# A change to a kernel

A Trainium2 kernel in raw Bass. Each change is traced through the code before it is run; then its result is given, and at the end why.

## The inputs

From the reference program:

~~~python
D_MODEL = 1024
BATCH = 1
SEQ = 256
DEPTH = 2
HEAD_DIM = 64
N_HEADS = D_MODEL // HEAD_DIM
ATTN_WIDTH = N_HEADS * HEAD_DIM
ATTN_SCALE = HEAD_DIM ** -0.5
N_MIXERS = 4
Q_BLOCK = 128
ROW_CHUNK = 128
REL_BUCKETS = 32
REL_MAX_DIST = 2048
DILATED_PAIRS = ((128, 1), (512, 4), (2048, 16))
SB_CLIP = 60.0
NSA_KV_HEADS = 4
NSA_GROUP = N_HEADS // NSA_KV_HEADS
NSA_KV_WIDTH = NSA_KV_HEADS * HEAD_DIM
NSA_CMP_LEN = 32
NSA_CMP_STRIDE = 16
NSA_CMP_HIDDEN = 256
NSA_SEL_BLOCK = 64
NSA_TOP_N = 16
NSA_WINDOW = 512
MOBA_BLOCK = 256
MOBA_TOP_K = 3
N_EXPERTS = 16
N_GROUPS = 4
EXPERTS_PER_GROUP = N_EXPERTS // N_GROUPS
MOE_TOP_K = 2
D_EXPERT = 256
MOE_BLOCK = 256
DEEPNORM_ALPHA = (2 * DEPTH) ** 0.25
DEEPNORM_BETA = (8 * DEPTH) ** -0.25
LN_EPS = 1e-5
NEG_INF = -1e30
FORCED_SCORE = 1e9
GROUP_HEADS = 4
GROUP_WIDTH = D_MODEL // N_GROUPS
HEAD_DIM_2 = GROUP_WIDTH // GROUP_HEADS
MIX_WIDTH = N_GROUPS * GROUP_WIDTH
CONV_WIDTH = 3
RWKV_DECAY_RANK = 64
RET_CHUNK = 128
def setup_inputs(seed=0):
    out = dict(first_inputs(seed))
    for name, value in second_inputs(seed + 1).items():
        if name != "x":
            out[name + "_2"] = value
    return out
def setup_inputs(seed=0):
    import zlib
    import numpy as np
    out = dict(_drawn_inputs(seed))
    spreads = {}
    factors = {'ffn1_norm_2': 3.624,
     'rwkv_w2_f_2': 8.0,
     'rwkv_w2_b_2': 8.0,
     'rwkv_a0_f_2': 4.785,
     'rwkv_a0_b_2': 4.973,
     'rwkv_a2_f_2': 4.368,
     'rwkv_a2_b_2': 4.38,
     'rwkv_k_k_2': 21.942,
     'rwkv_k_a_2': 5.891,
     'rwkv_lnx_g_2': 8.0,
     'rwkv_lnx_b_2': 30.454,
     'ret_gn_g_2': 7.527,
     'mla_q_a_norm_2': 8.0,
     'mla_kv_a_norm_2': 8.0,
     'ffn2_norm_2': 5.382,
     'final_norm_2': 8.29}
    for name, (base, spread) in spreads.items():
        noise = np.random.default_rng([zlib.crc32(name.encode()), seed]).standard_normal(out[name].shape)
        drawn = base * np.exp(spread * noise) if base else spread * noise
        out[name] = jnp.asarray(drawn.astype(out[name].dtype))
    for name, factor in factors.items():
        out[name] = (out[name] * factor).astype(out[name].dtype)
    return out
~~~

## The kernel

This version passes the check below. Parts that the changes do not touch are left out, as marked.

~~~python
from contextlib import ExitStack
import concourse.bass as bass
import numpy as np
from concourse import mybir
F32 = mybir.dt.float32
F32R = mybir.dt.float32r
I32 = mybir.dt.int32
U32 = mybir.dt.uint32
ALU = mybir.AluOpType
ACT = mybir.ActivationFunctionType
AX_X = mybir.AxisListType.X
P = 128
SEQ = 256
TILES = SEQ // P
D = 1024
KC = D // P
HD = 64
HEADS = 16
PAIRS = HEADS // 2
GROUPS = 3
DILATION = (1, 4, 16)
SPAN = (128, 512, 2048)
BUCKETS, BUCKET_DIST = 32, 2048
EXPERTS, EXPERT_FF = 16, 256
MOE_CHUNKS = EXPERTS * EXPERT_FF // P
FF_CHUNKS = 2816 // P
DEPTH = 2
ALPHA = (2 * DEPTH) ** 0.25
UNIT = 3 * KC * P
SLOTS = 4
NEG = -1e30
SB_CLIP = 60.0
CH = 64
MIX_HEADS = 4
U_CHUNKS = 30
# ... lines 36 to 39 left out
N_VEC = 54
W_W2, W_A2, W_G2, W_QB, W_KB, W_VB = 0, 256, 512, 768, 768 + 3 * 512, 768 + 3 * 512 + 256
N_SMALL = W_VB + 256
def bucket(dist):
    n = np.maximum(dist, 0)
    exact = BUCKETS // 2
    logf = np.log(np.maximum(n, 1).astype(np.float32) / np.float32(exact)) / np.float32(
        np.log(BUCKET_DIST / exact))
    large = np.minimum(exact + (logf * np.float32(BUCKETS - exact)).astype(np.int32), BUCKETS - 1)
    return np.where(n < exact, n, large)
def constants():
    r, c = np.arange(P)[:, None], np.arange(P)[None, :]
    out = {"ident": (r == c) * 1.0, "flip": (r + c == P - 1) * 1.0}
    def turn(half, lo, hi):
        m = np.zeros((P, P))
        for t in range(lo, hi):
            j = (t - lo) % (2 * half)
            if j < half:
                m[t + half, t] = -1.0
            else:
                m[t - half, t] = 1.0
        return m
# ... lines 62 to 79 left out
    out["keep"] = np.tile(np.concatenate([t % CH != 0, t % CH != CH - 1])[None] * 1.0, (P, 1))
    inv_r = 10000.0 ** (-(np.arange(32, dtype=np.float32)) / np.float32(32))
    inv_m = 10000.0 ** (-(np.arange(16, dtype=np.float32)) / np.float32(16))
    out["inv"] = np.stack([np.tile(inv_r.astype(np.float32), 4), np.tile(inv_m.astype(np.float32), 8)], 1)
    out["eps"] = np.tile(np.array([[1e-5, 1e-6, 64e-5, 1.0, 0.0]]), (P, 1))
# ... lines 85 to 96 left out
    out["before"] = np.tile(lower4.reshape(1, 16), (P, 1))
    return {k: np.ascontiguousarray(v, np.float32) for k, v in out.items()}
CONST_ORDER = ["ident", "flip", "turn_ret", "turn_mla", "ones_head", "ones", "sb_mask", "decay", "tri",
               "levels", "keep", "inv", "eps", "before"]
EARLY_ORDER = ["hot", "pick"]
def layout(inputs):
    f = {k: np.asarray(v) for k, v in inputs.items()}
    def rows(w):
        return w.reshape(-1, P, w.shape[-1]).transpose(1, 0, 2)
    def glu(gate, up, down):
        n = gate.shape[1] // P
        g = gate.reshape(KC, P, n, P).transpose(2, 1, 0, 3).reshape(n, P, -1)
        u = up.reshape(KC, P, n, P).transpose(2, 1, 0, 3).reshape(n, P, -1)
        return np.concatenate([g, u, down.reshape(n, P, D)], 2)
# ... lines 111 to 164 left out
    def __init__(self):
        self.count = [0] * SLOTS
        self.silent = [0] * SLOTS
        self.next = 0
        self.units = 0
    def take(self, n, parts=True):
        out = []
        self.units += n if parts else 0
        for _ in range(n):
            out.append((self.next, self.count[self.next]))
            self.count[self.next] += 1
            self.next = (self.next + 1) % SLOTS
        return out
    def skip(self, slots, turns):
        for s in slots:
            self.count[s] += turns
def build_kernel(nc, d, out):
    ctx = ExitStack()
    consts = constants()
    with ctx:
        def sb(name, shape, dt=F32):
            return ctx.enter_context(nc.sbuf_tensor(name, shape, dt))
        def sem(name):
            return ctx.enter_context(nc.semaphore(name))
        base = nc.sbuf_base + -nc.sbuf_base % 32
        def place(name, at, shape, dt=F32):
            return nc.alloc_sbuf_tensor_at(name, shape, dt, offset=base + 4 * at)
        n_tab = sum(consts[k].shape[1] for k in CONST_ORDER)
        plan, at = {}, 0
        for name, size in (("x", TILES * D), ("xT_hi", KC * SEQ), ("xT_lo", KC * SEQ), ("oT", KC * SEQ),
                           ("ring", SLOTS * UNIT), ("small", N_SMALL), ("rowv", 2 * D), ("zero", 256), ("stat", 32),
                           ("lead", 8), ("PC", 16), ("om", 8), ("scratch", 22016), ("vec", DEPTH * N_VEC + 4),
                           ("tab", n_tab)):
            plan[name] = at
            at += size
        x = place("x_rows", plan["x"], [P, TILES, D])
        xT_hi = place("xT_hi", plan["xT_hi"], [P, KC, SEQ], F32R)
        xT_lo = place("xT_lo", plan["xT_lo"], [P, KC, SEQ], F32R)
        oT = place("oT", plan["oT"], [P, KC, SEQ])
        ring = place("ring", plan["ring"], [P, SLOTS, UNIT])
        ring_lo = place("ring_lo", plan["ring"], [P, SLOTS, UNIT], F32R)
        ring_hi = place("ring_hi", plan["scratch"] + 8192, [P, SLOTS, UNIT], F32R)
        tab = place("tab_sb", plan["tab"], [P, n_tab])
        small = place("small", plan["small"], [P, N_SMALL])
        early = place("early", plan["small"], [P, N_SMALL])
        vec = place("vec", plan["vec"], [P, DEPTH, N_VEC])
        rowv = place("rowv", plan["rowv"], [P, 2, D])
        stat = place("stat", plan["stat"], [P, TILES, 16])
        lead = place("lead", plan["lead"], [P, TILES, 4])
        zero = place("zero", plan["zero"], [P, 512], mybir.dt.bfloat16)
        scratch = place("scratch", plan["scratch"], [P, 22016])
        psum = ctx.enter_context(nc.psum_tensor("psum", [P, 8, 512], F32))
        rel_dram = nc.dram_tensor("rel_dram", [HEADS, GROUPS * 3 * P], F32, kind="Internal").ap()
        at, T = 0, {}
        for k in CONST_ORDER:
            T[k] = tab[:, at:at + consts[k].shape[1]]
            at += consts[k].shape[1]
        eps = {k: T["eps"][:, i:i + 1] for i, k in enumerate(("ln", "rms", "gn", "one", "zero"))}
        def carve(at, *shape):
            size = int(np.prod(shape))
            v = scratch[:, at:at + size]
            names = "abcd"[:len(shape)]
            if len(shape) == 1:
                return v
            return v.rearrange(f"p ({' '.join(names)}) -> p {' '.join(names)}",
                               **{n: s for n, s in zip(names[1:], shape[1:])})
        glu_s = carve(0, SLOTS, SEQ)
        glu_t = carve(1024, SLOTS, SEQ)
        glu_hi = place("glu_hi", plan["scratch"] + 2048, [P, SLOTS, SEQ], F32R)
        glu_lo = place("glu_lo", plan["scratch"] + 3072, [P, SLOTS, SEQ], F32R)
        hn = carve(4096, TILES, D)
        route_w = carve(4096, EXPERTS, SEQ)
        pick = early[:, 0:2048].rearrange("p (e n) -> p e n", e=EXPERTS)
        router_w = early[:, 2048:2176].rearrange("p (k e) -> p k e", k=KC)
        router_b = early[:, 2176:2192]
        rt = carve(0, 1024)
        hot = carve(19712, GROUPS * 3 * P)
        rel_tab = carve(20864, HEADS)
        rel_rows = carve(17408, GROUPS * 3 * P)
        xTr_hi = place("xTr_hi", plan["scratch"] + 5376, [P, KC, SEQ], F32R)
        xTr_lo = place("xTr_lo", plan["rowv"], [P, KC, SEQ], F32R)
        qk_sb = carve(0, 2, GROUPS, 2 * SEQ)
        v_sb = carve(3072, 2, GROUPS, TILES * P)
        bias_sb = carve(4608, 2, 2, GROUPS * SEQ)
        probs = carve(17408, 2, GROUPS * 3 * P)
        probsT = carve(19712, 2, GROUPS * 3 * P)
        soft = carve(7680, 4, 4)
        sb_qk = carve(0, 2, 2 * SEQ)
        sb_v = carve(1024, 2, SEQ)
        sb_z = carve(1536, 2, 3 * P)
        sb_a2 = (carve(2304, 2, 3 * P), carve(7424, 2, 3 * P))
        sb_p = carve(3072, 2, 3 * P)
        sb_r = carve(3840, 2, 3 * P)
        sb_aT = carve(4608, 2, 3 * P)
        ring_full = [sem(f"ring_full{i}") for i in range(SLOTS)]
        ring_free = [sem(f"ring_free{i}") for i in range(SLOTS)]
        x_loaded, ident_loaded, tables_loaded = sem("x_loaded"), sem("ident_loaded"), sem("tables_loaded")
        early_loaded, router_loaded = sem("early_loaded"), sem("router_loaded")
        rel_ready, rel_copied, rel_stored = sem("rel_ready"), sem("rel_copied"), sem("rel_stored")
        bias_full = [sem("bias_full0"), sem("bias_full1")]
        rowv_full, rowv_used = sem("rowv_full"), sem("rowv_used")
        acc_ready = sem("acc_ready")
        acc_used = sem("acc_used")
        var_ready, dev_ready = sem("var_ready"), sem("dev_ready")
        rows_ready = sem("rows_ready")
        turned, turned_used = sem("turned"), sem("turned_used")
        high_ready, low_ready = sem("high_ready"), sem("low_ready")
        o_high, o_low = sem("o_high"), sem("o_low")
        turned_high = sem("turned_high")
        gate_up, silu_ready, hidden_ready = sem("gate_up"), sem("silu_ready"), sem("hidden_ready")
        logits_ready, router_sig = sem("logits_ready"), sem("router_sig")
        gates_ready, gatesT_ready, gatesT_copied = sem("gates_ready"), sem("gatesT_ready"), sem("gatesT_copied")
        spread_ready, spread_copied = sem("spread_ready"), sem("spread_copied")
        qk_ready, qk_copied = sem("qk_ready"), sem("qk_copied")
        v_ready, v_copied = sem("v_ready"), sem("v_copied")
        scores_ready, max_ready, exp_ready = sem("scores_ready"), sem("max_ready"), sem("exp_ready")
        probs_ready, probsT_ready, probsT_copied = sem("probs_ready"), sem("probsT_ready"), sem("probsT_copied")
        o_ready, o_copied = sem("o_ready"), sem("o_copied")
        sb_qk_ready, sb_qk_copied = sem("sb_qk_ready"), sem("sb_qk_copied")
        sb_v_ready, sb_v_copied = sem("sb_v_ready"), sem("sb_v_copied")
        sb_scores, sb_clipped, sb_exp1, sb_soft = sem("sb_scores"), sem("sb_clipped"), sem("sb_exp1"), sem("sb_soft")
        sb_minus, sb_exp2, sb_att = sem("sb_minus"), sem("sb_exp2"), sem("sb_att")
        sb_aT_ready, sb_aT_copied = sem("sb_aT_ready"), sem("sb_aT_copied")
        sb_o_ready, sb_o_copied = sem("sb_o_ready"), sem("sb_o_copied")
        vec_loaded = sem("vec_loaded")
        dumped, zero_ready = sem("dumped"), sem("zero_ready")
        stored = sem("stored")
        acc = psum[:, 4:8, :].rearrange("p (t n) c -> p t (n c)", t=TILES)
        def load_units(sp, units, n, floats):
            r = sync_ring
            turns = n // SLOTS
            first = r.next
            lanes = [(first + k) % SLOTS for k in range(SLOTS)]
            def load(k, s, value, src):
                if not isinstance(value, int) or value > 0:
                    sp.wait_ge(ring_free[s], value)
                sp.dma_start(ring[:, s, 0:floats], src).then_inc(ring_full[s], 16)
# ... lines 302 to 331 left out
        sync_ring, pe_ring, act_ring, dve_ring = Ring(), Ring(), Ring(), Ring()
        def products(dst, w_hi, w_lo, m_hi, m_lo, start, stop, **kw):
            nc.tensor.matmul(dst, w_hi, m_hi, start=start, stop=False, **kw)
            nc.tensor.matmul(dst, w_hi, m_lo, start=False, stop=False, **kw)
            return nc.tensor.matmul(dst, w_lo, m_hi, start=False, stop=stop, **kw)
        def act_split(j, i=0, floats=UNIT):
            s = (act_ring.next + j) % SLOTS
            nc.scalar.wait_ge(ring_full[s], i * 16 + 16 * (act_ring.count[s] + j // SLOTS + 1))
            nc.scalar.copy(ring_hi[:, s, 0:floats], ring[:, s, 0:floats]).then_inc(high_ready, 1)
        def dve_split(j, i=0, floats=UNIT):
            s = (dve_ring.next + j) % SLOTS
            nc.vector.wait_ge(high_ready, i * SLOTS + (dve_ring.units + j + 1))
            nc.vector.tensor_tensor(ring_lo[:, s, 0:floats], ring[:, s, 0:floats],
                                    ring_hi[:, s, 0:floats].bitcast(F32), ALU.subtract).then_inc(low_ready, 1)
        def act_ahead():
            act_split(0)
            act_split(1)
        n_norm = [0, 0, 0, 0]
        class Uses:
            def __init__(self):
                self.acc = self.var = self.dev = self.rows = self.turned = self.rowv = self.o = 0
        pe_u, dve_u, act_u = Uses(), Uses(), Uses()
        def dve_add():
            nc.vector.wait_ge(acc_ready, dve_u.acc + 1)
            dve_u.acc += 1
            for t in range(TILES):
                nc.vector.tensor_tensor(x[:, t, :], x[:, t, :], acc[:, t, :], ALU.add).then_inc(acc_used, 1)
        def dve_norm(update, ln=False, rms=False, gain=None, turn=True, flip=False):
# ... lines 360 to 408 left out
            for side in range(2 if flip else 1):
                x_hi, x_lo = ((xT_hi, xT_lo), (xTr_hi, xTr_lo))[side]
                for b in range(4):
                    u.turned += 1
# ... lines 413 to 422 left out
        def act_norm(ln=False, rms=False, gain=None, turn=True, flip=False):
# ... lines 424 to 441 left out
            for side in range((2 if flip else 1) if turn else 0):
                x_hi = (xT_hi, xTr_hi)[side]
                for b in range(4):
                    u.turned += 1
                    nc.scalar.wait_ge(turned, u.turned)
                    if gain is None:
                        last = nc.scalar.copy(x_hi[:, 2 * b:2 * b + 2, :].rearrange("p c n -> p (c n)"), psum[:, b, :])
                    else:
                        for c in range(2):
                            last = nc.scalar.activation(x_hi[:, 2 * b + c, :], psum[:, b, c * SEQ:(c + 1) * SEQ],
                                                        ACT.Copy, scale=gain[:, 2 * b + c:2 * b + c + 1])
                    last.then_inc(turned_high, 1)
        def pe_warm(n, bank):
            for _ in range(n):
                nc.tensor.matmul(psum[:, bank, :], zero[:, 0:P], zero[:, 0:512], start=True, stop=True)
        def pe_turn(rows, flip=False, counted=True, warm=0):
            u = pe_u
# ... lines 459 to 478 left out
        def pe_project(ready, value):
            nc.tensor.wait_ge(ready, value)
            for u, (s, _) in enumerate(pe_ring.take(4)):
# ... lines 482 to 485 left out
                for c in range(2):
                    k = 2 * u + c
                    for t in range(TILES):
                        tok = slice(t * P, (t + 1) * P)
                        for n in range(2):
                            cols = slice(c * D + n * 512, c * D + (n + 1) * 512)
                            last = products(psum[:, 4 + 2 * t + n, :], xT_hi[:, k, tok], xT_lo[:, k, tok],
                                            ring_hi[:, s, cols], ring_lo[:, s, cols],
                                            start=(k == 0), stop=(k == KC - 1))
                last.then_inc(ring_free[s], 1)
            pe_u.o += 4
            end_project()
        def pe_project_some(slots, units, first=True, last_units=True, ready=None, value=0):
            for u in units:
# ... lines 500 to 513 left out
                last.then_inc(ring_free[s], 1)
        def end_project(bank=0):
            nc.tensor.matmul(psum[0:1, bank, 0:1], zero[:, 0:1], zero[:, 0:1], start=True, stop=True)\
              .then_inc(acc_ready, 1)
            pe_u.acc += 1
        def act_output(u, ready, value):
            nc.scalar.wait_ge(ready, value)
            nc.scalar.copy(xT_hi[:, 2 * u:2 * u + 2, :], oT[:, 2 * u:2 * u + 2, :]).then_inc(o_high, 1)
            act_u.o += 1
        def dve_output(u):
            dve_u.o += 1
            nc.vector.wait_ge(o_high, dve_u.o)
            nc.vector.tensor_tensor(xT_lo[:, 2 * u:2 * u + 2, :], oT[:, 2 * u:2 * u + 2, :],
                                    xT_hi[:, 2 * u:2 * u + 2, :].bitcast(F32), ALU.subtract).then_inc(o_low, 1)
        glu_done = {"pe": 0, "act": 0, "dve": 0}
        def steps(engine, n, body):
            turns, rest = divmod(n, SLOTS)
            with engine.Fori(0, turns) as i:
                for j in range(SLOTS):
                    body(i, j)
            for j in range(rest):
                body(0, turns * SLOTS + j)
        def pe_glu(chunks):
            base, s0, units = glu_done["pe"], pe_ring.next, pe_ring.units
            def gates(i, j):
                s = (s0 + j) % SLOTS
                nc.tensor.wait_ge(low_ready, i * SLOTS + (units + j + 1))
                for part in range(2):
                    for k in range(KC):
                        cols = slice(part * D + k * P, part * D + (k + 1) * P)
                        last = products(psum[:, j % SLOTS, part * SEQ:(part + 1) * SEQ],
                                        ring_hi[:, s, cols], ring_lo[:, s, cols], xT_hi[:, k, :], xT_lo[:, k, :],
                                        start=(k == 0), stop=(k == KC - 1))
                last.then_inc(gate_up, 1)
            def down(i, j):
                s = (s0 + j) % SLOTS
                nc.tensor.wait_ge(hidden_ready, i * SLOTS + (base + j + 1))
                for t in range(TILES):
                    tok = slice(t * P, (t + 1) * P)
                    for h in range(2):
                        cols = slice(2 * D + h * 512, 2 * D + (h + 1) * 512)
                        last = products(psum[:, 4 + 2 * t + h, :], glu_hi[:, j % SLOTS, tok], glu_lo[:, j % SLOTS, tok],
                                        ring_hi[:, s, cols], ring_lo[:, s, cols],
                                        start=False, stop=False, skip_group_check=True)
                last.then_inc(ring_free[s], 1)
            def step(i, j):
                gates(i, j + 1)
                down(i, j)
            if pe_u.acc:
                nc.tensor.wait_ge(acc_used, 2 * pe_u.acc)
            for b in range(4):
                nc.tensor.matmul(psum[:, 4 + b, :], zero[:, 0:P], zero[:, 0:512], start=True, stop=False)
            gates(0, 0)
            steps(nc.tensor, chunks - 1, step)
            down(0, chunks - 1)
            for b in range(4):
                last = nc.tensor.matmul(psum[:, 4 + b, :], zero[:, 0:P], zero[:, 0:512], start=False, stop=True)
            last.then_inc(acc_ready, 1)
            pe_ring.take(chunks)
            pe_u.acc += 1
            glu_done["pe"] += chunks
        def act_glu(chunks, more=True):
            base = glu_done["act"]
            def silu(i, j):
                b = j % SLOTS
                nc.scalar.wait_ge(gate_up, i * SLOTS + (base + j + 1))
                nc.scalar.activation(glu_s[:, b, :], psum[:, b, 0:SEQ], ACT.Silu).then_inc(silu_ready, 1)
            def step(i, j):
                silu(i, j)
                act_split(j + 2, i)
            steps(nc.scalar, chunks - 2, step)
            silu(0, chunks - 2)
            act_ring.take(chunks)
            if more:
                act_split(0)
            silu(0, chunks - 1)
            if more:
                act_split(1)
            glu_done["act"] += chunks
        def dve_glu(chunks, weighted, more=True):
            base, v = glu_done["dve"], nc.vector
            def hidden(i, j):
                b = j % SLOTS
                v.wait_ge(silu_ready, i * SLOTS + (base + j + 1))
                v.tensor_tensor(glu_t[:, b, :], psum[:, b, SEQ:2 * SEQ], glu_s[:, b, :], ALU.mult)
                v.drain()
                if weighted:
                    w = route_w[:, bass.ds(i * (SLOTS // 2) + j // 2, 1), :].rearrange("p o n -> p (o n)")
                    v.tensor_tensor(glu_t[:, b, :], glu_t[:, b, :], w, ALU.mult)
                    v.drain()
                v.tensor_copy(glu_hi[:, b, :], glu_t[:, b, :])
                v.drain()
                v.tensor_tensor(glu_lo[:, b, :], glu_t[:, b, :], glu_hi[:, b, :].bitcast(F32), ALU.subtract)\
                 .then_inc(hidden_ready, 1)
            def step(i, j):
                hidden(i, j)
                dve_split(j + 2, i)
            steps(v, chunks - 2, step)
            hidden(0, chunks - 2)
            dve_ring.take(chunks)
            if more:
                dve_split(0)
            hidden(0, chunks - 1)
            if more:
                dve_split(1)
            glu_done["dve"] += chunks
        R = lambda at, *shape: rt[:, at:at + int(np.prod(shape))].rearrange(
            "p (" + " ".join("abcd"[:len(shape)]) + ") -> p " + " ".join("abcd"[:len(shape)]),
            **{n: s for n, s in zip("bcd"[:len(shape) - 1], shape[1:])}) if len(shape) > 1 else rt[:, at:at + shape[0]]
# ... lines 623 to 636 left out
        def pe_router(l):
# ... lines 638 to 640 left out
            for t in range(TILES):
                for k in range(KC):
                    if t == 0 and k == 0:
                        nc.tensor.wait_ge(turned_used, pe_u.turned)
                    for part, half in enumerate((xT_hi, xT_lo)):
                        last = nc.tensor.matmul(psum[:, 0, t * EXPERTS:(t + 1) * EXPERTS],
                                                half[:, k, t * P:(t + 1) * P].bitcast(F32), router_w[:, k, :],
                                                start=(k == 0 and part == 0), stop=(k == KC - 1 and part == 1))
            last.then_inc(logits_ready, 1)
            pe_warm(24, 3)
# ... lines 651 to 663 left out
        def act_router(l):
            nc.scalar.wait_ge(logits_ready, l + 1)
            nc.scalar.activation(score, psum[:, 0, 0:TILES * EXPERTS].rearrange("p (t e) -> p t e", t=TILES),
                                 ACT.Sigmoid).then_inc(router_sig, 1)
# ... lines 668 to 725 left out
        def width(t):
            return P * (t + 1)
        def pe_rel_bias():
            nc.tensor.wait_ge(early_loaded, 48)
            nc.tensor.wait_ge(zero_ready, 1)
            for g in range(GROUPS):
                last = nc.tensor.matmul(psum[0:HEADS, 4 + g, 0:3 * P], rel_tab[0:BUCKETS + 1, :],
                                        hot[0:BUCKETS + 1, g * 3 * P:(g + 1) * 3 * P], start=True, stop=True)
            last.then_inc(rel_ready, 1)
        def pe_dilated():
            pe = nc.tensor
            def project_qk(p, g, par, turn):
                pe.wait_ge(low_ready, 3 * p + (3 * turn + g + 1))
                if not (isinstance(p, int) and p == 0 and g == 0):
                    pe.wait_ge(qk_copied, 3 * p + g)
                for part in range(2):
                    for k in range(KC):
                        cols = slice(k * 384 + part * P, k * 384 + (part + 1) * P)
                        last = products(psum[:, 0, part * SEQ:(part + 1) * SEQ], ring_hi[:, g, cols],
                                        ring_lo[:, g, cols], xT_hi[:, k, :], xT_lo[:, k, :],
                                        start=(k == 0), stop=(k == KC - 1))
                last.then_inc(qk_ready, 1)
            def project_v(p, g, par):
                if not (isinstance(p, int) and p == 0 and g == 0):
                    pe.wait_ge(v_copied, 3 * p + g)
                for t in range(TILES):
                    for k in range(KC):
                        tok, cols = slice(t * P, (t + 1) * P), slice(k * 384 + 2 * P, k * 384 + 3 * P)
                        last = products(psum[:, 1, tok], xT_hi[:, k, tok], xT_lo[:, k, tok],
                                        ring_hi[:, g, cols], ring_lo[:, g, cols],
                                        start=(k == 0), stop=(k == KC - 1))
                last.then_inc(v_ready, 1)
            def scores(p, u, par):
                a, t = divmod(u, 2)
                if u == 0:
                    pe.wait_ge(qk_copied, 3 * p + 3)
                if u >= 2 or not isinstance(p, int) or p:
                    pe.wait_ge(max_ready, 4 * p + u - 1)
                for g in range(GROUPS):
                    dst = psum[:, 4, g * P:(g + 1) * P] if t == 0 else psum[:, 2 + g // 2, g % 2 * SEQ:(g % 2 + 1) * SEQ]
                    last = pe.matmul(dst, qk_sb[a * HD:(a + 1) * HD, par, g, t * P:(t + 1) * P],
                                     qk_sb[a * HD:(a + 1) * HD, par, g, SEQ:SEQ + width(t)], start=True, stop=True)
                last.then_inc(scores_ready, 1)
            def turn_probs(p, u, par):
                a, t = divmod(u, 2)
                pe.wait_ge(probs_ready, 4 * p + u + 1)
                for b in range(GROUPS * (t + 1)):
                    last = pe.transpose(psum[:, 5 + b // 4, b % 4 * P:(b % 4 + 1) * P],
                                        probs[:, a, (3 * t + b) * P:(3 * t + b + 1) * P], T["ident"])
                last.then_inc(probsT_ready, 1)
# ... lines 776 to 791 left out
            def body(p, par, more):
                qk = lambda g: more and project_qk(p + 1, g, 1 - par, 0)
                vv = lambda g: more and project_v(p + 1, g, 1 - par)
                scores(p, 0, par); scores(p, 1, par); qk(0)
                turn_probs(p, 0, par); scores(p, 2, par); vv(0)
                weigh(p, 0, par); turn_probs(p, 1, par); qk(1)
                scores(p, 3, par); weigh(p, 1, par); turn_probs(p, 2, par); vv(1)
                weigh(p, 2, par); qk(2)
                turn_probs(p, 3, par); vv(2); weigh(p, 3, par)
# ... lines 801 to 816 left out
        def loop_pairs(engine, body):
            body(0, 0, True, True)
            body(1, 1, True, True)
            with engine.Fori(1, PAIRS // 2 - 1) as i:
                body(i * 2, 0, True, True)
                body(i * 2 + 1, 1, True, True)
            body(PAIRS - 2, 0, True, False)
            body(PAIRS - 1, 1, False, False)
        def unit_cols(t):
            return slice(3 * P * t, 3 * P * t + GROUPS * width(t))
        def dve_dilated():
            v = nc.vector
            def take_v(p, g, par):
                v.wait_ge(v_ready, 3 * p + g + 1)
                v.tensor_copy(v_sb[:, par, g, :], psum[:, 1, 0:SEQ]).then_inc(v_copied, 1)
# ... lines 832 to 849 left out
            def normalise(p, u, par):
                a, t = divmod(u, 2)
                v.wait_ge(exp_ready, 4 * p + u + 1)
                v.reciprocal(soft[:, u, 3:4], soft[:, u, 2:3])
                v.drain()
                v.tensor_scalar(probs[:, a, unit_cols(t)], probs[:, a, unit_cols(t)], soft[:, u, 3:4], None,
                                ALU.mult).then_inc(probs_ready, 1)
            def split(p, g):
                v.wait_ge(high_ready, 3 * p + (g + 1))
                v.tensor_tensor(ring_lo[:, g, :], ring[:, g, :], ring_hi[:, g, :].bitcast(F32), ALU.subtract)\
                 .then_inc(low_ready, 1)
            def body(p, par, more, more2):
# ... lines 862 to 889 left out
        def bias_count(p, par):
            if isinstance(p, int):
                return 32 * (p // 2 + 1)
            return p * 16 + (32 if par == 0 else 16)
        def act_dilated():
            act = nc.scalar
            def take_qk(p, g, par):
                act.wait_ge(qk_ready, 3 * p + g + 1)
                act.copy(qk_sb[:, par, g, 0:SEQ].rearrange("p (t n) -> p t n", t=TILES),
                         psum[:, 0, 0:SEQ].rearrange("p (t n) -> p t n", t=TILES)[:, :, ::-1])
                act.copy(qk_sb[:, par, g, SEQ:2 * SEQ], psum[:, 0, SEQ:2 * SEQ]).then_inc(qk_copied, 1)
            def exps(p, u, par):
                a, t = divmod(u, 2)
                act.wait_ge(max_ready, 4 * p + u + 1)
                act.activation(probs[:, a, unit_cols(t)], probs[:, a, unit_cols(t)], ACT.Exp,
                               bias=soft[:, u, 1:2], accum_out=soft[:, u, 2:3]).then_inc(exp_ready, 1)
            def take_probs(p, u, par):
                a, t = divmod(u, 2)
                act.wait_ge(probsT_ready, 4 * p + u + 1)
                src = psum[:, 5:7, :].rearrange("p b c -> p (b c)")[:, 0:GROUPS * width(t)]
                act.copy(probsT[:, a, unit_cols(t)], src).then_inc(probsT_copied, 1)
            def split(p, g):
                act.wait_ge(ring_full[g], 16 * p + 16)
                act.copy(ring_hi[:, g, :], ring[:, g, :]).then_inc(high_ready, 1)
            def body(p, par, more, more2):
                qk = lambda g: more and take_qk(p + 1, g, 1 - par)
                exps(p, 0, par); exps(p, 1, par); more and split(p + 1, 1); qk(0)
                take_probs(p, 0, par); exps(p, 2, par); take_probs(p, 1, par); more and split(p + 1, 2); qk(1)
                take_probs(p, 2, par); exps(p, 3, par); more2 and split(p + 2, 0); qk(2)
                if not more:
                    act_split(0, floats=2 * D)
                    act_output(0, v_copied, GROUPS * PAIRS)
                take_probs(p, 3, par)
# ... lines 923 to 934 left out
        def pool_rows(n, rows=2):
            if n:
                nc.gpsimd.wait_ge(rowv_used, n)
            nc.gpsimd.dma_start(rowv[:, 0:rows, :], d["row_vectors"][2 * n:2 * n + rows].partition_broadcast(P))\
                .then_inc(rowv_full, 16)
# ... lines 940 to 942 left out
            def load(p, par):
                for a in range(2):
                    src = bass.AP(tensor=rel_dram.tensor, offset=p * (2 * GROUPS * 3 * P) + a * GROUPS * 3 * P,
                                  ap=[[1, P], [3 * P, GROUPS], [1, SEQ]])
                    pool.dma_start(bias_sb[:, par, a, :].rearrange("p (g c) -> p g c", g=GROUPS), src)\
                        .then_inc(bias_full[par], 16)
# ... lines 949 to 954 left out
        def pe_sticks():
# ... lines 956 to 958 left out
            def project_qk(p):
                s, _ = slots[p % SLOTS]
                pe.wait_ge(low_ready, units + p + 1)
                if not (isinstance(p, int) and p == 0):
                    pe.wait_ge(sb_qk_copied, p)
                for part, (hi, lo) in enumerate(((xT_hi, xT_lo), (xTr_hi, xTr_lo))):
                    for k in range(KC):
                        cols = slice(k * 384 + part * P, k * 384 + (part + 1) * P)
                        last = products(psum[:, 0, part * SEQ:(part + 1) * SEQ], ring_hi[:, s, cols],
                                        ring_lo[:, s, cols], hi[:, k, :], lo[:, k, :],
                                        start=(k == 0), stop=(k == KC - 1))
                last.then_inc(sb_qk_ready, 1)
            def project_v(p):
                s, _ = slots[p % SLOTS]
                if not (isinstance(p, int) and p == 0):
                    pe.wait_ge(sb_v_copied, p)
                for t in range(TILES):
                    for k in range(KC):
                        tok, cols = slice(t * P, (t + 1) * P), slice(k * 384 + 2 * P, k * 384 + 3 * P)
                        last = products(psum[:, 1, tok], xTr_hi[:, k, tok], xTr_lo[:, k, tok],
                                        ring_hi[:, s, cols], ring_lo[:, s, cols],
                                        start=(k == 0), stop=(k == KC - 1))
                last.then_inc(sb_v_ready, 1)
            def scores(p, a):
                par = p % 2
                if a == 0:
                    pe.wait_ge(sb_qk_copied, p + 1)
                q, k = sb_qk[a * HD:(a + 1) * HD, par, 0:SEQ], sb_qk[a * HD:(a + 1) * HD, par, SEQ:2 * SEQ]
                if p:
                    pe.wait_ge(sb_clipped, p * 2 + a - 1)
                first = pe.matmul(psum[:, 2 + a, 0:P], q[:, 0:P], k[:, P:SEQ], start=True, stop=True)
                if a == 0:
                    first.then_inc(ring_free[slots[p % SLOTS][0]], 1)
                pe.matmul(psum[:, 2 + a, P:3 * P], q[:, P:SEQ], k, start=True, stop=True).then_inc(sb_scores, 1)
            def turn_att(p, a):
                pe.wait_ge(sb_att, p * 2 + (a + 1))
                for b in range(3):
                    last = pe.transpose(psum[:, 4 + a, b * P:(b + 1) * P], sb_a2[p % 2][:, a, b * P:(b + 1) * P], T["ident"])
                last.then_inc(sb_aT_ready, 1)
# ... lines 998 to 1028 left out
            def take_v(p, par):
                v.wait_ge(sb_v_ready, p + 1)
                v.tensor_copy(sb_v[:, par, :], psum[:, 1, 0:SEQ]).then_inc(sb_v_copied, 1)
            def clip(p, a):
                v.wait_ge(sb_scores, p * 2 + (a + 1))
                z, sb_a = sb_z[:, a, :], sb_a2[p % 2]
                v.tensor_scalar(z, psum[:, 2 + a, 0:3 * P], 0.125, SB_CLIP, ALU.mult, ALU.min)
                v.drain()
                v.tensor_scalar(z, z, -SB_CLIP, None, ALU.max)
                v.drain()
                v.scalar_tensor_tensor(out=sb_a[:, a, :], in0=z, scalar=-1.0, in1=z, op0=ALU.mult, op1=ALU.min)\
                 .then_inc(sb_clipped, 1)
            mask = T["sb_mask"].unsqueeze(1).broadcast_to([P, 2, P])
            def own(buf, a):
                return buf[:, a, 0:2 * P].rearrange("p (b c) -> p b c", b=2)
            def suffix(p, a):
                v.wait_ge(sb_exp1, p * 2 + (a + 1))
                v.scalar_tensor_tensor(out=sb_p[:, a, :], in0=sb_z[:, a, :], scalar=0.0, in1=sb_a2[p % 2][:, a, :],
                                       op0=ALU.max, op1=ALU.add)
                v.drain()
                v.tensor_tensor(own(sb_p, a), own(sb_p, a), mask, ALU.mult)
                v.drain()
                v.tensor_tensor_scan(sb_r[:, a, 0:P], T["ones"][:, 0:P], sb_p[:, a, 0:P], 0.0, ALU.mult, ALU.add)
                v.tensor_tensor_scan(sb_r[:, a, P:3 * P], T["ones"], sb_p[:, a, P:3 * P], 0.0, ALU.mult, ALU.add)
                v.drain()
                v.tensor_tensor(sb_p[:, a, :], sb_z[:, a, :], sb_r[:, a, :], ALU.subtract).then_inc(sb_minus, 1)
            def strict(p, a):
                v.wait_ge(sb_exp2, p * 2 + (a + 1))
                att = own(sb_a2[p % 2], a)
                v.tensor_tensor(att, att, mask, ALU.mult).then_inc(sb_att, 1)
            def chain(p, low=None):
                clip(p, 0); clip(p, 1)
                if low is not None:
                    split(low)
                suffix(p, 0); suffix(p, 1); strict(p, 0); strict(p, 1)
            def split(u):
                dve_split(u, floats=UNIT if u < PAIRS else 2 * D)
# ... lines 1066 to 1082 left out
        def act_sticks():
            act = nc.scalar
            def take_qk(p, par):
                act.wait_ge(sb_qk_ready, p + 1)
                act.copy(sb_qk[:, par, :], psum[:, 0, :]).then_inc(sb_qk_copied, 1)
            def logs(p):
                for func, bias in ((ACT.Exp, eps["zero"]), (ACT.Ln, eps["one"])):
                    for a in range(2):
                        if func == ACT.Exp:
                            act.wait_ge(sb_clipped, p * 2 + (a + 1))
                        z = sb_a2[p % 2][:, a, :]
                        last = act.activation(z, z, func, bias=bias)
                        if func == ACT.Ln:
                            last.then_inc(sb_exp1, 1)
                    act.drain()
            def weights(p):
                for a in range(2):
                    act.wait_ge(sb_minus, p * 2 + (a + 1))
                    act.activation(sb_a2[p % 2][:, a, :], sb_p[:, a, :], ACT.Exp).then_inc(sb_exp2, 1)
            def split(u):
                act_split(u, floats=UNIT if u < PAIRS else 2 * D)
# ... lines 1104 to 1109 left out
            for p in range(PAIRS):
                if p + 1 < PAIRS:
                    logs(p + 1)
                for a in range(2):
                    act.wait_ge(sb_aT_ready, p * 2 + (a + 1))
                    act.copy(sb_aT[:, a, :], psum[:, 4 + a, 0:3 * P]).then_inc(sb_aT_copied, 1)
                if p + 1 < PAIRS:
                    weights(p + 1)
# ... lines 1118 to 1151 left out
        rw_T, rw_TT = carve(0, 16, P), carve(2048, 16, P)
        xT = place("xT_free", plan["xT_hi"], [P, KC, SEQ])
        rw_Y = xT[:].rearrange("p k n -> p (k n)").rearrange("p (i n) -> p i n", i=16)
        rw_BK = xT[:].rearrange("p k n -> p (k n)").rearrange("p (d t w n) -> p d t w n", d=4, t=TILES, w=2)
# ... lines 1156 to 1162 left out
        rw_Sc = carve(18 * SEQ, 4, HD)
        rw_PC = place("rw_PC", plan["PC"], [P, 4, 4])[:]
        rw_om = place("rw_om", plan["om"], [P, 2])[:]
        pr_lw, pr_a = carve(B0, 4, SEQ), carve(B0 + 1024, 4, SEQ)
        pr_L, pr_E1 = carve(B0 + 2048, 4, SEQ), carve(B0 + 3072, 4, SEQ)
# ... lines 1168 to 1193 left out
        def both(buf):
            return buf.unsqueeze(1)
        def col(l, c, n=1):
            return vec[:, l, c:c + n]
        TWO_PI = 2 * np.pi
# ... lines 1199 to 1201 left out
        ROUND = 1.5 * 2 ** 23
# ... lines 1203 to 1225 left out
        def act_rope_tables():
            nc.scalar.wait_ge(ang_ready, 1)
            nc.scalar.activation(rope, ang, ACT.Sin).then_inc(rope_ready, 1)
            nc.scalar.drain()
        def pe_inputs(l):
            pe = nc.tensor
            def body(i, units, first, slots):
                for u in range(units):
                    s, turn = slots[u]
                    pe.wait_ge(low_ready, 4 * i + (base + first // 3 + u + 1))
                    for c in range(3):
                        m = 3 * u + c
# ... lines 1238 to 1241 left out
                        for k in range(KC):
                            cols = slice(k * 384 + c * P, k * 384 + (c + 1) * P)
                            last = products(psum[:, m % 4, 0:SEQ], ring_hi[:, s, cols], ring_lo[:, s, cols],
                                            xT_hi[:, k, :], xT_lo[:, k, :], start=(k == 0), stop=(k == KC - 1))
                        last.then_inc(u_ready, 1)
# ... lines 1247 to 1255 left out
            body(0, 2, 24, slots[8:])
        def take_inputs(engine, copy, odd, copied, split, l):
            def body(i, n, first):
                for m in range(odd, n, 2):
                    engine.wait_ge(u_ready, 12 * i + 28 * l + first + m + 1)
                    dst = uT[:, first + m, :] if isinstance(i, int) else \
                        uT[:, bass.ds(i * 12 + m, 1), :].rearrange("p o n -> p (o n)")
                    copy(dst, psum[:, m % 4, 0:SEQ]).then_inc(copied, 1)
                    if n == 12 and m + 2 >= m // 3 * 3 + 3:
                        split(m // 3 + 2, i)
            with engine.Fori(0, 2) as i:
                body(i, 12, 0)
            body(0, 4, 24)
# ... lines 1269 to 1357 left out
        def act_retention(l):
# ... lines 1359 to 1362 left out
            act.wait_ge(rt_vT, l + 1)
            act.copy(rt_v.rearrange("p t n -> p (t n)"), psum[:, 2, :]).then_inc(rt_v_copied, 1)
            act.activation(ml_n, uT[:, U_QA:U_QA + 4, :], ACT.Square).then_inc(ml_squared, 1)
            act.wait_ge(ml_summed, l + 1)
# ... lines 1367 to 1374 left out
        ML_SCALE = 96 ** -0.5
        RR = slice(64, 96)
# ... lines 1377 to 1418 left out
        def act_latent(l):
            act = nc.scalar
            act.wait_ge(ml_qkv, l + 1)
            act.copy(ml_q, psum[:, 4:6, :].rearrange("p b (h n) -> p (b h) n", h=2)).then_inc(ml_q_copied, 1)
            for h in range(MIX_HEADS):
                act.wait_ge(ml_max, MIX_HEADS * l + h + 1)
# ... lines 1425 to 1429 left out
            for h in range(MIX_HEADS):
                act.wait_ge(ml_pT_ready, MIX_HEADS * l + h + 1)
                act.copy(ml_pT[:, h, :, :].rearrange("p k n -> p (k n)"), psum[:, h, :]).then_inc(ml_pT_copied, 1)
        def dve_latent(l):
            v = nc.vector
# ... lines 1435 to 1466 left out
        def cell(s):
            return [(d, c4, c4 // 2, c4 % 2) for d, c4 in ((0, s), (1, 3 - s))]
        def index(a, dp, t):
            return 8 * a + 2 * dp + t
        PAIRED = [i + 8 * a for i in range(8) for a in range(2)]
# ... lines 1472 to 1623 left out
        def act_rwkv(l):
# ... lines 1625 to 1658 left out
            for s in range(4):
                dd, c4, t, o = cell(s)[1]
                tok = slice(o * HD, (o + 1) * HD)
                act.wait_ge(rw_Gr, 4 * l + s + 1)
                act.copy(rw_G[tok, 2:4, :].rearrange("p d n -> p (d n)"), psum[tok, 0, 2 * P:4 * P]).then_inc(rw_Gc_a, 1)
                act.wait_ge(rw_Ur, 4 * l + s + 1)
                act.copy(rw_U[tok, 2:4, :].rearrange("p d n -> p (d n)"), psum[tok, 1, 2 * P:4 * P]).then_inc(rw_Uc_a, 1)
            act.wait_ge(rw_cent, l + 1)
            act.activation(pr_t2, rw_y, ACT.Square).then_inc(rw_csq, 1)
# ... lines 1668 to 1670 left out
        def dve_rwkv(l):
            v = nc.vector
            HALF = float(np.exp(-0.5))
# ... lines 1674 to 1804 left out
        def sync_second_block(sp):
            for l in range(DEPTH):
                load_units(sp, d["ff_w"][2 * l], FF_CHUNKS, UNIT)
                load_units(sp, d["mix_w"][l], U_CHUNKS // 3, UNIT)
                load_units(sp, d["proj_w"][2 + l], 4, 2 * D)
                load_units(sp, d["ff_w"][2 * l + 1], FF_CHUNKS, UNIT)
            sp.wait_ge(final_ready, 1)
            sp.dma_start(out[0].rearrange("(t p) n -> p t n", p=P), hn).then_inc(stored, 16)
            sp.wait_ge(stored, 16)
        def pool_second_block():
            pool = nc.gpsimd
            pool.wait_ge(rowv_used, 4)
            pool.dma_start(pos_i, d["positions"].partition_broadcast(P)).then_inc(pos_loaded, 16)
            for l in range(DEPTH):
                if l:
                    pool.wait_ge(rw_done, l)
                pool.dma_start(small[:], d["small_w"][l]).then_inc(small_loaded, 16)
            pool.wait_ge(rw_done, DEPTH)
            pool.dma_start(rowv[:, 0:1, :], d["row_vectors"][8:9].partition_broadcast(P)).then_inc(rowv_full, 16)
# ... lines 1824 to 1882 left out
        def _(sp):
            sp.dma_start(x[:], d["x"].rearrange("(t p) n -> p t n", p=P)).then_inc(x_loaded, 16)
            sp.dma_start(tab[:, 0:P], d["tables"][:, 0:P]).then_inc(ident_loaded, 16)
            load_dilated(sp)
            load_units(sp, d["proj_w"][0], 4, 2 * D)
            load_units(sp, d["moe_w"][0], MOE_CHUNKS, UNIT)
            load_units(sp, d["sb_w"], PAIRS, UNIT)
            load_units(sp, d["proj_w"][1], 4, 2 * D)
            load_units(sp, d["moe_w"][1], MOE_CHUNKS, UNIT)
            sync_second_block(sp)
# ... lines 1893 to 1968 left out
_OUT = (1, SEQ, D)
def kernel(**inputs):
    import concourse.bacc as bacc
    from concourse.bass_utils import run_bass_kernel_spmd as run
    arrays = layout(inputs)
    nc = bacc.Bacc("TRN2", target_bir_lowering=False, num_devices=1)
    d = {k: nc.dram_tensor(k, v.shape, mybir.dt.from_np(v.dtype), kind="ExternalInput").ap()
         for k, v in arrays.items()}
    out = nc.dram_tensor("out", _OUT, F32, kind="ExternalOutput").ap()
    build_kernel(nc, d, out)
    r = run(nc, [arrays], core_ids=[0])
    return r.results[0]["out"]
~~~

## The check

Each version is built for the chip and then run in the instruction-level simulator with its race detector on. The run must end, and the outputs must be finite and agree with the reference within bounds. A version can fail by a data race, a semaphore race, a deadlock, NaN or inf, wrong values, a read of memory that it has not written, or a refusal by the build. The simulator fills memory that was never written with NaN and refuses most reads of bytes that still belong to an earlier tile.

## Change 1, to the kernel above

~~~diff
--- before.py
+++ after.py
@@ -200,6 +200,7 @@
         x = place("x_rows", plan["x"], [P, TILES, D])
         xT_hi = place("xT_hi", plan["xT_hi"], [P, KC, SEQ], F32R)
         xT_lo = place("xT_lo", plan["xT_lo"], [P, KC, SEQ], F32R)
+        xT_both = place("xT_both", plan["xT_hi"], [P, 2, KC, SEQ], F32R)
         oT = place("oT", plan["oT"], [P, KC, SEQ])
         ring = place("ring", plan["ring"], [P, SLOTS, UNIT])
         ring_lo = place("ring_lo", plan["ring"], [P, SLOTS, UNIT], F32R)
@@ -228,7 +229,7 @@
                 return v
             return v.rearrange(f"p ({' '.join(names)}) -> p {' '.join(names)}",
                                **{n: s for n, s in zip(names[1:], shape[1:])})
-        glu_s = carve(0, SLOTS, SEQ)
+        glu_c = carve(0, 2, 2, SEQ)
         glu_t = carve(1024, SLOTS, SEQ)
         glu_hi = place("glu_hi", plan["scratch"] + 2048, [P, SLOTS, SEQ], F32R)
         glu_lo = place("glu_lo", plan["scratch"] + 3072, [P, SLOTS, SEQ], F32R)
@@ -272,6 +273,7 @@
         o_high, o_low = sem("o_high"), sem("o_low")
         turned_high = sem("turned_high")
         gate_up, silu_ready, hidden_ready = sem("gate_up"), sem("silu_ready"), sem("hidden_ready")
+        cross_copied, gate_summed = sem("cross_copied"), sem("gate_summed")
         logits_ready, router_sig = sem("logits_ready"), sem("router_sig")
         gates_ready, gatesT_ready, gatesT_copied = sem("gates_ready"), sem("gatesT_ready"), sem("gatesT_copied")
         spread_ready, spread_copied = sem("spread_ready"), sem("spread_copied")
@@ -541,9 +543,11 @@
                 for part in range(2):
                     for k in range(KC):
                         cols = slice(part * D + k * P, part * D + (k + 1) * P)
-                        last = products(psum[:, j % SLOTS, part * SEQ:(part + 1) * SEQ],
-                                        ring_hi[:, s, cols], ring_lo[:, s, cols], xT_hi[:, k, :], xT_lo[:, k, :],
-                                        start=(k == 0), stop=(k == KC - 1))
+                        bank = 2 * (j % 2) + part
+                        nc.tensor.matmul(psum[:, bank, :].rearrange("p (w n) -> p w n", w=2), ring_hi[:, s, cols],
+                                         xT_both[:, :, k, :], start=(k == 0), stop=False)
+                        last = nc.tensor.matmul(psum[:, bank, 0:SEQ], ring_lo[:, s, cols], xT_hi[:, k, :],
+                                                start=False, stop=(k == KC - 1))
                 last.then_inc(gate_up, 1)
             def down(i, j):
                 s = (s0 + j) % SLOTS
@@ -575,9 +579,11 @@
         def act_glu(chunks, more=True):
             base = glu_done["act"]
             def silu(i, j):
-                b = j % SLOTS
+                b = j % 2
                 nc.scalar.wait_ge(gate_up, i * SLOTS + (base + j + 1))
-                nc.scalar.activation(glu_s[:, b, :], psum[:, b, 0:SEQ], ACT.Silu).then_inc(silu_ready, 1)
+                nc.scalar.copy(glu_c[:, b, :, :], psum[:, 2 * b:2 * b + 2, SEQ:2 * SEQ]).then_inc(cross_copied, 1)
+                nc.scalar.wait_ge(gate_summed, i * SLOTS + (base + j + 1))
+                nc.scalar.activation(glu_c[:, b, 0, :], glu_c[:, b, 0, :], ACT.Silu).then_inc(silu_ready, 1)
             def step(i, j):
                 silu(i, j)
                 act_split(j + 2, i)
@@ -593,9 +599,14 @@
         def dve_glu(chunks, weighted, more=True):
             base, v = glu_done["dve"], nc.vector
             def hidden(i, j):
-                b = j % SLOTS
+                b, c = j % SLOTS, j % 2
+                v.wait_ge(cross_copied, i * SLOTS + (base + j + 1))
+                v.tensor_tensor(glu_c[:, c, 0, :], psum[:, 2 * c, 0:SEQ], glu_c[:, c, 0, :], ALU.add)\
+                 .then_inc(gate_summed, 1)
+                v.tensor_tensor(glu_c[:, c, 1, :], psum[:, 2 * c + 1, 0:SEQ], glu_c[:, c, 1, :], ALU.add)
+                v.drain()
                 v.wait_ge(silu_ready, i * SLOTS + (base + j + 1))
-                v.tensor_tensor(glu_t[:, b, :], psum[:, b, SEQ:2 * SEQ], glu_s[:, b, :], ALU.mult)
+                v.tensor_tensor(glu_t[:, b, :], glu_c[:, c, 1, :], glu_c[:, c, 0, :], ALU.mult)
                 v.drain()
                 if weighted:
                     w = route_w[:, bass.ds(i * (SLOTS // 2) + j // 2, 1), :].rearrange("p o n -> p (o n)")
~~~

### Trace

1. The hunks in order.
- `xT_both`, F32R `[P, 2, KC, SEQ]`, is placed at `plan["xT_hi"]`.
- `glu_s` (4 slots of 256) becomes `glu_c = carve(0, 2, 2, SEQ)`.
- Two semaphores are added: `cross_copied` and `gate_summed`.
- `gates`: chunk j uses banks `2 * (j % 2) + part`. One 512-column matmul and one 256-column matmul replace the three products.
- `silu`: a two-bank copy into `glu_c`, a wait on `gate_summed`, then an in-place Silu.
- `hidden`: a wait on `cross_copied`, two adds, a drain, and a multiply from `glu_c`.

2. Does `xT_both` cover the right bytes? The plan puts `xT_hi` (8*256 = 2048 floats) directly before `xT_lo` (2048 floats). `xT_both` spans 4096 floats, so index 0 is `xT_hi` and index 1 is `xT_lo`. No instruction writes under the name `xT_both`. The bytes are written as F32R through `xT_hi` (the ACT copies counted by `turned_high`) and through `xT_lo` (DVE, partly in omitted lines). Both names are fixed addresses with the same dtype, so the data is present and rounded. No plan growth occurs.

3. Operand legality of the wide matmul. The moving operand `xT_both[:, :, k, :]` is 128 partitions, then [2048, 2], [1, 256], which is 512 columns. The output `psum[:, bank, :]` viewed as 2x256 is exactly one 2 KiB bank. The stationary operand is `ring_hi[:, s, cols]`, 128 columns. The Trainium skill's PSUM page limits one matmul output to one bank of 512 fp32, which is met exactly.

4. Arithmetic. For k = 0 the wide matmul starts: columns 0:256 get w_hi*m_hi and columns 256:512 get w_hi*m_lo. The narrow one adds w_lo*m_hi to 0:256. For k = 1..7 both accumulate. The three terms of `products` are present, split over two column ranges that the adds rejoin.

5. Do the start flags damage anything? By the same skill page, `first_mm` clears the whole bank on the quadrants written. Each bank now holds one group: part 0 in bank 2c, part 1 in bank 2c+1. The k = 0 wide matmul sets the bits on all 512 columns, so every later one adds. Columns 256:512 never receive a matmul with `stop=True`; only 0:256 does, at k = 7. The skill says `last_mm` has no observable effect and that a synchronised read in the middle of a group is allowed. `skip_group_check=True` on `down` shows that there is some group check. If it keeps groups by bank, the k = 7 stop closes this one. Its granularity is not in the printed code, so a small doubt remains.

6. PSUM reuse by PE. The order is gates(0), then gates(1), down(0), gates(2), down(1), and so on.
- gates(0) writes banks 0,1; gates(1) writes 2,3; gates(2) writes 0,1 again.
- Before gates(2), down(0) waited `hidden_ready >= base + 1`. That increment follows both DVE adds of chunk 0. The adds follow `cross_copied >= base + 1`, so the ACT read of both banks is also finished.
- Middle trip i = 1, j = 3: gates takes j+1 = 4, banks 0,1 (chunk 8). down(1, 2) of the same turn waited for `4 + base + 3`, chunk 6, the previous user of banks 0,1. Closed.
- Last, chunks = 22: `steps` gets 21, giving 5 turns and rest 1. body(0, 20) makes gates(21) on banks 2,3 after down(19). For 32 chunks there are 31 steps, 7 turns and rest 3, and parity stays even per turn because SLOTS = 4.

7. Bank collisions between engines. ACT reads 2b and 2b+1 for chunk j while DVE waits on `cross_copied`. DVE then reads 2c and 2c+1; meanwhile ACT runs Silu in SBUF, splits, or copies chunk j+1 from the other pair. gates(j+1) also writes the other pair, and ACT reads that pair only after `gate_up` for j+1. No two engines share a bank at once.

8. Cycle of waits? ACT at chunk j: `gate_up`, copy, inc `cross_copied`, wait `gate_summed`. DVE: wait `cross_copied`, add, inc `gate_summed`, second add, drain, wait `silu_ready`. The first add needs no Silu, so ACT always proceeds. ACT then splits unit j+2, which needs `ring_full`; the slot's earlier user was chunk j-2. down(j-2) depends on hidden(j-2) only. At the tail, DVE hidden(n-2) depends on ACT silu(n-2), which precedes `act_split(0)`; hidden(n-1) follows `dve_split(0)`, whose `high_ready` comes from that split. No cycle.

9. Semaphore values. Both new ones rise once per chunk, each from one engine. Thresholds use `i * SLOTS + (base + j + 1)`, with base from `glu_done["act"]` and `glu_done["dve"]`, both raised by the same chunk counts. Chunk 0 waits for 1; trip i = 2, j = 1 waits for 10; the tail of a first call with 32 chunks waits for 32. A lagging increment from another source cannot meet the wait.

10. `glu_c` reuse. The copy for chunk 2 overwrites pair 0. It waits `gate_up` of chunk 2, which lies behind down(0) and hidden(0), whose multiply had read both halves of the pair before a drain. ACT's Silu writes `glu_c[:, b, 0, :]` while DVE's second add touches index 1, a disjoint range. DVE reads the add's result after `v.drain()` and the Silu after its wait. The copy's write and the Silu's read on ACT are ordered through `cross_copied`, DVE and `gate_summed`.

11. Operands. `psum[:, 2 * b:2 * b + 2, SEQ:2 * SEQ]` is [P, 2, 256], matching `glu_c[:, b, :, :]`. Each DVE add takes one PSUM and one SBUF tensor. Same-address in-place adds are element by element, and the final multiply has two SBUF inputs, both on partitions 0-127.

12. Phase entry. Formerly the first two chunks touched banks 0 and 1; now they touch 0 to 3 before hidden(0), and the copies write scratch 0:1024 instead of 0:512. Could an earlier reader be active? After a norm, banks 0-3 hold transposes read by ACT and DVE; the gates need every k of `xT_hi` and `xT_lo`, so a full `turned_used` wait must stand ahead (`pe_router` shows one; `pe_turn` is partly omitted). For the expert phase, the spread of gate weights into `route_w` passes through PSUM in omitted lines of `pe_router` and `dve_router`. Its banks and its last wait are not visible. The `rt` scratch feeds gates and their transposes, and PE consumes those before its first gate matmul in program order, which bounds the earlier DVE use. The bank question stays open and is not guessed.

13. Phase exit. down(n-1) waits for the last hidden, so banks 0-3 are free of readers before PE moves on. Accumulator banks 4-7 and their seed matmuls are untouched.

14. Weighing. No printed line shows a fault. The riskiest new access is gates(j+2) overwriting a bank pair still being copied or added; it is closed by `nc.tensor.wait_ge(hidden_ready, ...)` in `down` together with DVE's `cross_copied` wait. Remaining doubts are a PSUM reader left over from the hidden spread lines, which would be a race, then the group check. The forecast is a pass.

Verdict before the run: it passes the check (chance of passing: 77 in 100).

### Result

The version read memory that it had not written, or went out of bounds.

~~~text
RuntimeError: Attempt to read data for sbuf tensor xT_both_52 (id: 9) accessed memory that's potentially conflicting with
  - xT_hi_50 (line 191, 
~~~

## Trying a fix

The message refuses a read through `xT_both_52` (id 9) of bytes that still belong to `xT_hi_50`; its "line 191" belongs to the `xT_hi` entry, and the rest is cut. `xT_both` is a third allocation over 2 * 8 * 256 = 4096 floats from `plan["xT_hi"]`. The copies in `act_norm` write the first 2048 as `xT_hi`; `xT_lo` holds the next 2048. No instruction writes as `xT_both`, yet the new wide matmul in `gates` reads `xT_both[:, :, k, :]`. Step 2 took equal address and dtype as enough. The added `place` line set it off. Writers and readers must share one allocation, so `xT_hi` and `xT_lo` should be its two views. That repairs every use at once. `glu_c` is already a view of `scratch`, so it lacks this slip.

~~~diff
--- before.py
+++ after.py
@@ -199,7 +199,6 @@
             at += size
         x = place("x_rows", plan["x"], [P, TILES, D])
-        xT_hi = place("xT_hi", plan["xT_hi"], [P, KC, SEQ], F32R)
-        xT_lo = place("xT_lo", plan["xT_lo"], [P, KC, SEQ], F32R)
         xT_both = place("xT_both", plan["xT_hi"], [P, 2, KC, SEQ], F32R)
+        xT_hi, xT_lo = xT_both[:, 0, :, :], xT_both[:, 1, :, :]
         oT = place("oT", plan["oT"], [P, KC, SEQ])
         ring = place("ring", plan["ring"], [P, SLOTS, UNIT])
~~~

All writes through `xT_hi` and `xT_lo` now belong to `xT_both`, so the wide read finds its owner. Addresses, dtype, space total and semaphore counts stay the same, and the printed uses only slice, rearrange or bitcast the halves. A left-out line might need a tensor handle rather than a view. The refused read may also have hidden a group check on columns 256:512, which never receive `stop=True`, or a leftover PSUM reader at phase entry. A pass is more likely. Chance of passing: 73 in 100.

The patched version passed the check.

The run confirms that `xT_hi` and `xT_lo` as views of `xT_both` satisfy the check, with no second fault behind it; the patched version was not run on a chip. The patch moves the same bytes in the same order as before, so it quiets an ownership check rather than changing the program. It adds no wait and gives up no overlap and no part of the change.

## Why change 1 failed

The stated check refuses most reads of bytes that still belong to an earlier tile; this rule comes from the check and the message. Before the change, printed reads used the name that wrote the bytes, though tensors overlapped: DMA fills `ring` and the splits read it; `dve_split` then writes `ring_lo` and PE reads that. From the layout a chip would read the intended data; no chip run shows it.

The trace in hindsight. Step 2 went wrong. It recorded "No instruction writes under the name `xT_both`" and then closed on "Both names are fixed addresses with the same dtype, so the data is present and rounded." The evidence was in hand, and the check's own rule on ownership was not applied to it. Comparing writer and reader names would have shown the refusal at the first wide matmul.

Step 14 repeated the error: it said no printed line shows a fault and ranked a pair overwrite as the riskiest access. The doubts of steps 5 and 12, the group check and a leftover PSUM reader, concern code that the patched version keeps unchanged; its pass shows that neither stops the simulator there, and settles nothing about a chip.

To carry over. When a change adds a second placed tensor over live bytes to read them in a wider shape, check that the last writer used that same tensor or a view of it; equal address and dtype do not satisfy this simulator's ownership check.
